# A change to a kernel

A Trainium2 kernel in Tile. Each change is traced through the code before it is run; then its result is given, and at the end why.

## The inputs

From the reference program:

~~~python
D_MODEL = 1024
BATCH = 1
SEQ = 1024
DEPTH = 2
DEC_BATCH = 8
DEC_SEQ = 1
PAST_LEN = 4096
PAGE_SIZE = 128
N_META = 16
N_A_LAYERS = DEPTH // 2
N_B_LAYERS = DEPTH - N_A_LAYERS
NORM_EPS = 1e-6
GDN_HEADS = 8
GDN_DK = 128
GDN_DV = 128
GDN_CONV = 4
GDN_CHUNK = 64
GDN_KEY = GDN_HEADS * GDN_DK
GDN_VAL = GDN_HEADS * GDN_DV
GDN_QKV = 2 * GDN_KEY + GDN_VAL
GDN_IN = GDN_QKV + GDN_VAL + 2 * GDN_HEADS
MLA_HEADS = 8
MLA_Q_LORA = 384
MLA_KV_LORA = 256
MLA_NOPE = 128
MLA_ROPE = 64
MLA_V = 128
MLA_SCALE = 1.0 / math.sqrt(MLA_NOPE + MLA_ROPE)
ROPE_THETA = 10000.0
Q_BLOCK = 128
D_FF = 2816
FFN_CONV = 3
kernel_name = 'yoco_gdn_mla_convffn_step'
~~~

The reference program's inputs, by name, type and shape:

~~~text
x_prompt: float32 [1, 1024, 1024]
x_sample: float32 [8, 1, 1024]
state_delta_S: float32 [1, 8, 8, 128, 128]
state_delta_conv: float32 [1, 8, 3, 3072]
state_ffn_conv: float32 [2, 8, 2, 5632]
cache_kv_latent: float32 [320, 128, 256]
cache_k_rope: float32 [320, 128, 64]
page_table: int32 [8, 32]
meta_tokens: float32 [16, 1024]
a_norm_pre: float32 [1, 1024]
a_norm_post: float32 [1, 1024]
a_w_in: float32 [1, 1024, 4112]
a_conv_w: float32 [1, 4, 3072]
a_log: float32 [1, 8]
a_dt_bias: float32 [1, 8]
a_out_norm: float32 [1, 128]
a_w_out: float32 [1, 1024, 1024]
kv_norm: float32 [1024]
kv_w_a: float32 [1024, 320]
kv_a_norm: float32 [256]
kv_w_uk: float32 [256, 8, 128]
kv_w_uv: float32 [256, 8, 128]
b_norm_pre: float32 [1, 1024]
b_norm_post: float32 [1, 1024]
b_w_q_a: float32 [1, 1024, 384]
b_q_a_norm: float32 [1, 384]
b_w_q_b: float32 [1, 384, 1536]
b_w_out: float32 [1, 1024, 1024]
f_norm_pre: float32 [2, 1024]
f_norm_post: float32 [2, 1024]
f_w_up: float32 [2, 1024, 5632]
f_conv_w: float32 [2, 3, 5632]
f_conv_b: float32 [2, 5632]
f_w_down: float32 [2, 2816, 1024]
~~~

## The kernel

This version passes the check below. Parts that the changes do not touch are left out, as marked.

~~~python
import heapq
import math
from contextlib import ExitStack
import numpy as np
import concourse.bass as bass
import concourse.tile as tile
from concourse import mybir
from concourse._compat import with_exitstack
F32 = mybir.dt.float32
F32R = mybir.dt.float32r
I32 = mybir.dt.int32
AF = mybir.ActivationFunctionType
ALU = mybir.AluOpType
AX = mybir.AxisListType
PSUM = bass.MemoryType.PSUM
DRAM = bass.MemoryType.DRAM
P = 128
D = 1024
KT = D // P
NS = 8
NM = 16
SEQ = 1024
NP = NM + SEQ
T = NS + NP
CH = [(0, 280), (280, 384), (664, 384)]
# ... lines 26 to 28 left out
H = 8
QKV = 3072
C = 116
NCK = 9
PADT = C * NCK
FF = 2816
NFT = FF // P
# ... lines 36 to 48 left out
def tile_step(ctx: ExitStack, tc: tile.TileContext, I, O, stop=None):
    nc = tc.nc
    V, A, G, PE, SP = nc.vector, nc.scalar, nc.gpsimd, nc.tensor, nc.sync
# ... lines 52 to 55 left out
    cp = ctx.enter_context(tc.tile_pool(name="const", bufs=1))
    xs_ = {}
    def open_x(nm, order=(0, 2, 1)):
        es = ExitStack()
        xp = es.enter_context(tc.tile_pool(name=nm, bufs=1, side="right", reuse_waits="tile"))
        xs_["es"] = es
        hl = {}
        for c in order:
            for x in "hl":
                hl[x, c] = xp.tile([P, KT, CH[c][1]], F32R, name=f"{nm}{x}{c}")
        return [hl["h", c] for c in range(3)], [hl["l", c] for c in range(3)]
    def open_acc():
        es = ExitStack()
        xp = es.enter_context(tc.tile_pool(name="acc", bufs=1, side="right", reuse_waits="tile"))
        xs_["acc"] = es
        return [xp.tile([P, KT, n], F32, name=f"acc{c}") for c, (_, n) in enumerate(CH)]
    dp = ctx.enter_context(tc.tile_pool(name="scratch", bufs=1, space=DRAM))
    wg = ctx.enter_context(tc.tile_pool(name="w", bufs=2, side="right"))
    ug = ctx.enter_context(tc.tile_pool(name="u", bufs=3, side="right"))
    mg = ctx.enter_context(tc.tile_pool(name="mm", bufs=2, space=PSUM))
    def utile(nm):
        return ug.tile([P, 388], F32, tag="u", name=nm)
    def mtile(nm):
        return mg.tile([P, 512], F32, tag="mm", name=nm)
    epst = cp.tile([P, 1], F32, name="epst")
    G.memset(epst, EPS)
    def rsqrt(dst, src, scale, n=P):
        A.activation(dst, src, AF.Ln, bias=epst[:n], scale=scale)
        A.activation(dst, dst, AF.Exp, scale=-0.5)
    ident = cp.tile([P, P], F32, name="ident")
    SP.dma_start(ident, I["c_ident"])
    ones = cp.tile([P, P], F32, name="ones")
    G.memset(ones, 1.0)
    xh, xl = open_x("xa", ORD)
    x_d = dp.tile([P, KT, T], F32, name="x_d")
    RS = cp.tile([P, T], F32, name="RS")
    vec = cp.tile([P, 80], F32, name="vec")
    vcol = {}
    fcv = cp.tile([P, 2, 4, 2 * NFT], F32, name="fcv")
    acv = cp.tile([P, 96], F32, name="acv")
    def load_tokens(xt, bi):
        if bi == 0:
            SP.dma_start(xt[0:NS, :], I["x_sample"].rearrange("b o d -> (b o) d"))
            SP.dma_start(xt[NS:NS + NM, :], I["meta_tokens"])
        else:
            SP.dma_start(xt, I["x_prompt"][0, 128 * (bi - 1):128 * bi, :])
    def act_set():
        tc.keep_in_program_order(A.preload_act_table_set("natural_log_exp_and_others"))
    def silu(*ts):
        for t in ts:
# ... lines 106 to 143 stand in the diff
            rsqrt(ss[:n], ss[:n], 1.0 / D, n)
            V.tensor_scalar(xt[:n], xt[:n], ss[:n], None, op0=ALU.mult)
# ... lines 146 to 152 stand in the diff
                V.tensor_tensor(xl[c][:, 4 * hf:4 * hf + 4, o:o + n], px[:, :, :n],
                                xh[c][:, 4 * hf:4 * hf + 4, o:o + n], op=ALU.subtract)
    def vc(nm, k=0):
        return vec[:, vcol[nm] + k:vcol[nm] + k + 1]
    def wsplit(pool, st, kt, m, fold, tag, out=None):
        if fold is not None:
            fo = vec[:, vcol[fold]:vcol[fold] + kt]
            G.tensor_tensor(st, st, bc(fo, [P, kt, m]), op=ALU.mult)
        if out is None:
            hi = pool.tile([P, KT * P], F32R, tag=tag + "h", name="wh")
            lo = pool.tile([P, KT * P], F32R, tag=tag + "l", name="wl")
        else:
            hi, lo = out(), out()
        hi, lo = (t[:, :kt * m].rearrange("p (k m) -> p k m", k=kt) for t in (hi, lo))
        A.copy(hi, st)
        V.tensor_tensor(lo, st, hi, op=ALU.subtract)
        return hi, lo
    def wprep(pool, src, kt, m, fold=None, tag="w", out=None):
        st = pool.tile([P, KT * P], F32, tag=tag + "s", name="ws", bufs=1)[:, :kt * m].rearrange("p (k m) -> p k m", k=kt)
        SP.dma_start(st, src)
        return wsplit(pool, st, kt, m, fold, tag, out)
    def mm3(ps, wh, wl, ah, al, start, stop):
        PE.matmul(ps, wh, ah, start=start, stop=False)
        PE.matmul(ps, wh, al, start=False, stop=False)
        PE.matmul(ps, wl, ah, start=False, stop=stop)
    def proj(ps, wh, wl, c):
        for k in range(KT):
            mm3(ps, wh[:, k, :], wl[:, k, :], xh[c][:, k, :], xl[c][:, k, :], k == 0, k == KT - 1)
    def stat(pp, aps, n, dst, dim):
        sm = utile("st_sum")
        for k, a in enumerate(aps):
            sq = utile("st_sq") if k else sm
            A.activation(sq[:, :n], a, AF.Square)
            if k:
                V.tensor_tensor(sm[:, :n], sm[:, :n], sq[:, :n], op=ALU.add)
        ps = pp("st_ps")
        PE.matmul(ps[:, :n], ones, sm[:, :n], start=True, stop=True)
        rsqrt(dst, ps[:, :n], 1.0 / dim)
    def boundary(pp, wide, c, wname, split=True, halves=False, store=False):
        t0, n = CH[c]
# ... lines 193 to 195 left out
        def add_sq(sm, k):
            sq = wide("sq") if k else sm
            A.activation(pair(sq), a_[:, k:k + 2, :], AF.Square)
            if k:
                V.tensor_tensor(sm[:, :2 * n], sm[:, :2 * n], sq[:, :2 * n], op=ALU.add)
        def finish(sm, out):
# ... lines 202 to 205 left out
            rsqrt(out, ps[:, :n], 1.0 / D)
        def residual(k):
            ts = wide("xr")
            ts = [(pair(ts[0]), slice(k, k + 2))] if len(ts) == 1 else [(t[:, :n], k + j) for j, t in enumerate(ts)]
            for t, ks in ts:
                if halves:
                    G.tensor_tensor(t, xh[c][:, ks, :], xl[c][:, ks, :], op=ALU.add)
# ... lines 213 to 215 left out
        r = utile("st_r")
        sm = wide("s0")
        for k in range(0, KT, 2):
            add_sq(sm, k)
        finish(sm, r[:, :n])
        for k in range(0, KT, 2):
            res = residual(k)
            V.tensor_tensor(a_[:, k:k + 2, :], a_[:, k:k + 2, :], r[:, :n].unsqueeze(1).to_broadcast([P, 2, n]), op=ALU.mult)
            for j in range(2):
                V.scalar_tensor_tensor(a_[:, k + j, :], a_[:, k + j, :], vc(wname, k + j), res[j],
                                       op0=ALU.mult, op1=ALU.add)
# ... lines 227 to 229 left out
        for k in range(0, KT, 2):
            A.copy(xh[c][:, k:k + 2, :], a_[:, k:k + 2, :])
            add_sq(sm, k)
            G.tensor_tensor(xl[c][:, k:k + 2, :], a_[:, k:k + 2, :], xh[c][:, k:k + 2, :], op=ALU.subtract)
# ... lines 234 to 236 left out
    def outp(w, src_d, groups, pool, p0, p1, first=False, skip=0, ob=4):
        def span(c):
            t0, n = CH[c]
            return (t0, n, 0) if c else (t0 + skip, n - skip, skip)
        def prep(g):
            return [wprep(wg, w[P * h:P * h + P, :].rearrange("p (k m) -> p k m", m=P), KT, P, out=out) for h, out in g]
        yield p0
        nxt = None
        tot, q0 = sum(len(g) for g in groups), p0
        for gi, g in enumerate(groups):
            ws = nxt or prep(g)
            dq = (p1 - p0) * len(g) / tot
            for ci, c in enumerate(ORD):
                t0, n, s = span(c)
                yield q0 + dq * ci / 3.0
                hl = []
                for h, _ in g:
                    t = utile("of")
                    SP.dma_start(t[:, :n], src_d[h][:, t0:t0 + n])
                    oh, ol = (pool.tile([P, 384], F32R, tag="og" + x, name="og" + x, bufs=ob)[:, :n] for x in "hl")
                    A.copy(oh, t[:, :n])
                    V.tensor_tensor(ol, t[:, :n], oh, op=ALU.subtract)
                    hl.append((oh, ol))
                for m in range(KT):
                    yield q0 + dq * (8 * ci + m) / 24.0
                    ps = mtile("psop")
                    for i in range(len(g)):
                        mm3(ps[:, :n], ws[i][0][:, m, :], ws[i][1][:, m, :], hl[i][0], hl[i][1], i == 0, i == len(g) - 1)
                    a = acc[c][:, m, s:]
                    if first and gi == 0:
                        A.copy(a, ps[:, :n])
                    else:
                        V.tensor_tensor(a, a, ps[:, :n], op=ALU.add)
                    if ci == 1 and m == 0 and gi + 1 < len(groups):
                        nxt = prep(groups[gi + 1])
            q0 += dq
    def dump(nm):
        with tc.tile_pool(name="dump", bufs=1) as pool:
            for c, (t0, n) in enumerate(CH):
                tt = pool.tile([P, KT, 384], F32, name="dumpt")
                V.tensor_tensor(tt[:, :, :n], xh[c], xl[c], op=ALU.add)
                SP.dma_start(O[nm][:, :, t0:t0 + n], tt[:, :, :n])
    og_d = [dp.tile([P, T], F32, name=f"og_d{h}") for h in range(H)]
    gcd = dp.tile([NCK * H, C], F32, name="gcd")
    egd = dp.tile([NS, H], F32, name="egd")
    ud = [dp.tile([4 * NCK, 32, 32], F32, name=f"ud{i}") for i in range(2)]
    xd = [dp.tile([4 * NCK, 32, 32], F32, name=f"xd{i}") for i in range(2)]
    LC = 32 + NP
# ... lines 285 to 294 stand in the diff
    bt = gp.tile([C, NCK, H], F32, name="bt")
    nbt = gp.tile([C, NCK, H], F32, name="nbt")
    gc = gp.tile([C, NCK, H], F32, name="gc")
    egc = gp.tile([C, NCK, H], F32, name="egc")
    etl = gp.tile([C, NCK, H], F32, name="etl")
    eg8 = gp.tile([NS, H], F32, name="eg8")
    neg8 = gp.tile([NS, H], F32, name="neg8")
    be8 = gp.tile([NS, H], F32, name="be8")
    egB = gp.tile([P, NS, H], F32, name="egB")
    X = gp.tile([C, NCK, C], F32, name="X")
    Tt = gp.tile([P, NCK, 64], F32, name="Tt")
    kqz = gp.tile([P, NS * 64], F32, name="kqz")
# ... lines 307 to 338 stand in the diff
            A.activation(tmp, tmp, AF.Exp)
# ... lines 340 to 359 stand in the diff
        A.activation(eg8, eg8, AF.Exp)
        V.tensor_scalar(neg8, eg8, -1.0, None, op0=ALU.mult)
        SP.dma_start(egd, eg8)
        SP.dma_start(egB, egd.rearrange("s h -> (s h)").partition_broadcast(P))
        ps1 = psA.tile([P, NCK, H], F32, tag="g", name="psgc")
        PE.matmul(ps1[:C], triu, gt, start=True, stop=True)
        V.tensor_copy(gc, ps1[:C])
        ps1 = psS.tile([P, NCK, H], F32, tag="s", name="psgl")
        PE.matmul(ps1[:C], ones[:C, :C], gt, start=True, stop=True)
        V.tensor_tensor(etl, ps1[:C], gc, op=ALU.subtract)
        A.activation(etl, etl, AF.Exp)
        A.activation(egc, gc, AF.Exp)
        A.activation(bt, ps[:C, :, 8:16], AF.Sigmoid)
        A.activation(be8, ps8[:NS, 8:16], AF.Sigmoid)
        act_set()
# ... lines 375 to 386 stand in the diff
        tiles += [(h, 0), (h, 1), (h, 2)] + ([(h - 1, 3)] if h else [])
    tiles.append((H - 1, 3))
    prepped = {}
    def prep(n):
        if n < len(tiles) and n not in prepped:
# ... lines 392 to 445 stand in the diff
        return t[:, 32 + C * k:32 + C * k + C]
    def sum_sq(dst, ps, g):
        sq = rp.tile([C, P], F32, tag="sq", name="sq")
        for i in range(3):
            A.activation(sq, ps[:C, i, :], AF.Square, accum_out=dst[:, 3 * g + i:3 * g + i + 1])
    def chunks(h, p0, p1):
        pos = lambda f: p0 + (p1 - p0) * f
        yield pos(0.0)
        hd = heads[h]
        qt, kt, vt = hd["q"], hd["k"], hd["v"]
        ps = psA.tile([P, 3, P], F32, tag="g", name="pscs")
        for ti in range(3):
            PE.transpose(ps[:11, ti, :], hd["cs"][:, ti, :], ident)
        csT = rp.tile([11, 3, P], F32, tag="qkv8", name="csT")
        A.copy(csT, ps[:11])
        SP.dma_start(O["s_delta_conv"][0, :, 2, :].rearrange("s (t c) -> s t c", t=3)[:, :, P * h:P * h + P], csT[0:8])
        SP.dma_start(O["p_delta_conv"][0, 0].rearrange("s (t c) -> s t c", t=3)[:, :, P * h:P * h + P], csT[8:11])
        ps = psA.tile([P, 3, P], F32, tag="g", name="psq8")
        for i, t in enumerate((qt, kt, vt)):
            PE.transpose(ps[:NS, i, :], t[:, 0:29:4], ident)
        qkv8 = hd["qkv8"] = rp.tile([NS, 3, P], F32, tag="qkv8", name="qkv8")
        A.copy(qkv8, ps[:NS])
        E = hd["E"] = hp.tile([C, NCK, C], F32, tag="E", name="E", bufs=2)
        KG = hp.tile([C, NCK, P], F32, tag="KG", name="KG")
        KL = hd["KL"] = hp.tile([C, NCK, P], F32, tag="KL", name="KL", bufs=2)
        U = hp.tile([C, NCK, C], F32, tag="U", name="U")
        ssk = rp.tile([C, NCK], F32, tag="ssk", name="ssk")
        ssq = rp.tile([C, NCK], F32, tag="ssq", name="ssq")
        egl = hd["egl"] = rp.tile([P, NCK], F32, tag="egl", name="egl")
        GCs = []
        for g in range(3):
            gs = slice(3 * g, 3 * g + 3)
            yield pos(0.02 + 0.10 * g)
            GC = rp.tile([P, 3, C], F32, tag="GC", name="GC", bufs=3)
            GCs.append(GC)
            SP.dma_start(GC, gcd.rearrange("(k h) c -> h k c", h=H)[h, gs, :].partition_broadcast(P))
            for i in range(3):
                k = 3 * g + i
                V.tensor_scalar(E[:, k, :], GC[:C, i, :], gc[:, k, h:h + 1], 0.0, op0=ALU.subtract, op1=ALU.min)
            A.activation(E[:, gs, :], E[:, gs, :], AF.Exp)
            G.tensor_tensor(E[:, gs, :], E[:, gs, :], triu.unsqueeze(1).to_broadcast([C, 3, C]), op=ALU.mult)
            A.activation(GC, GC, AF.Exp)
            G.tensor_copy(egl[:, gs], GC[:, :, C - 1])
            ps = psA.tile([P, 3, P], F32, tag="g", name="pstr")
            for i in range(3):
                PE.transpose(ps[:C, i, :], ck(kt, 3 * g + i), ident)
            sum_sq(ssk, ps, g)
            rk = rp.tile([C, 3], F32, tag="rk", name="rk")
            rsqrt(rk, ssk[:, gs], 1.0, C)
            Kh = rp.tile([C, 3, P], F32, tag="Kh", name="Kh")
            V.tensor_tensor(Kh, ps[:C], bc(rk, [C, 3, P]), op=ALU.mult)
            yield pos(0.05 + 0.10 * g)
            ps = psA.tile([P, 3, C], F32, tag="g", name="pskt")
            for i in range(3):
                PE.transpose(ps[:, i, :], Kh[:, i, :], ident[:C, :C])
            A.copy(kt[:, 32 + 3 * C * g:32 + 3 * C * (g + 1)], ps.rearrange("p a b -> p (a b)"))
            yield pos(0.08 + 0.10 * g)
            ps = psA.tile([P, 3, C], F32, tag="g", name="pskk")
            for i in range(3):
                PE.matmul(ps[:C, i, :], ck(kt, 3 * g + i), ck(kt, 3 * g + i), start=True, stop=True)
            for i in range(3):
                k = 3 * g + i
                V.scalar_tensor_tensor(U[:, k, :], ps[:C, i, :], bt[:, k, h:h + 1], E[:, k, :], op0=ALU.mult, op1=ALU.mult)
            G.tensor_tensor(KG[:, gs, :], Kh, bc(egc[:, gs, h], [C, 3, P]), op=ALU.mult)
            G.tensor_tensor(KL[:, gs, :], Kh, bc(etl[:, gs, h], [C, 3, P]), op=ALU.mult)
        yield pos(0.32)
        uds, xds = ud[h % 2], xd[h % 2]
        u4 = uds.rearrange("(b k) i j -> b i k j", b=4)
        for b, (b0, b1) in enumerate(BB):
            SP.dma_start(u4[b, :b1 - b0, :, :b1 - b0], U[b0:b1, :, b0:b1])
        ins = hp.tile([3 * NI, 32, 32], F32, tag="ins", name="ins")
        for q in range(3):
            SP.dma_start(ins[NI * q:NI * q + NI], uds)
        xs = rp.tile([3 * NI, 11, 32], F32, tag="xs", name="xs", bufs=1)
        SP.dma_start(xs, I["c_eye3"])
        for g in range(3):
            gs = slice(3 * g, 3 * g + 3)
            yield pos(0.33 + 0.04 * g)
            ps = psA.tile([P, 3, P], F32, tag="g", name="pstq")
            for i in range(3):
                PE.transpose(ps[:C, i, :], ck(qt, 3 * g + i), ident)
            sum_sq(ssq, ps, g)
            ps = psA.tile([P, 3, C], F32, tag="g", name="psqk")
            for i in range(3):
                PE.matmul(ps[:C, i, :], ck(kt, 3 * g + i), ck(qt, 3 * g + i), start=True, stop=True)
            V.tensor_tensor(E[:, gs, :], ps[:C], E[:, gs, :], op=ALU.mult)
            q3 = qt[:, 32 + 3 * C * g:32 + 3 * C * (g + 1)]
            G.tensor_tensor(q3, q3, GCs[g].rearrange("p a b -> p (a b)"), op=ALU.mult)
        frq = hd["frq"] = rp.tile([C, NCK], F32, tag="frq", name="frq")
        frq2 = hd["frq2"] = rp.tile([C, NCK], F32, tag="frq2", name="frq2")
        rsqrt(frq, ssq, 1.0, C)
        V.tensor_scalar(frq, frq, DKS, None, op0=ALU.mult)
        V.tensor_tensor(frq2, frq, frq, op=ALU.mult)
        Vt = hd["Vt"] = hp.tile([C, NCK, P], F32, tag="Vt", name="Vt")
        for g in range(3):
            ps = psA.tile([P, 3, P], F32, tag="g", name="psv")
            for i in range(3):
                PE.transpose(ps[:C, i, :], ck(vt, 3 * g + i), ident)
            A.copy(Vt[:, 3 * g:3 * g + 3, :], ps[:C])
        for j in range(31):
            yield pos(0.46 + 0.14 * j / 31)
            m, nr = 31 - j, j // 3 + 1
            tm = rp.tile([3 * NI, 176], F32, tag="tm", name="tm")
            t3 = tm[:, :nr * m].rearrange("p (k i) -> p k i", i=m)
# ... lines 550 to 612 left out
    def recur(h, p0, p1):
        pos = lambda f: p0 + (p1 - p0) * f
        yield pos(0.0)
        hd = heads[h]
        qt, E, uB, KL, wT = hd["q"], hd["E"], hd["Vt"], hd["KL"], hd["wT"]
        frq, frq2, egl, qkv8 = hd["frq"], hd["frq2"], hd["egl"], hd["qkv8"]
        S = None
        Ss = hp.tile([P, NS, P], F32, tag="Ss", name="Ss")
        SP.dma_start(Ss, I["state_delta_S"][0, :, h].rearrange("s k v -> k s v"))
        for g in range(3):
            gs = slice(3 * g, 3 * g + 3)
            pso = psB.tile([P, 3, P], F32, tag="o", name="pso")
            for i in range(3):
                yield pos(0.7 * (3 * g + i) / 9)
# ... lines 627 to 629 left out
                else:
                    p1_ = psS.tile([P, P], F32, tag="s", name="p1")
                    PE.matmul(p1_[:C, :], wT[:, k, :], S, start=True, stop=True)
                    PE.matmul(pso[:C, i, :], ck(qt, k), S, start=True, stop=False)
                    vn = rp.tile([C, P], F32, tag="vn", name="vn")
                    V.scalar_tensor_tensor(vn, p1_[:C, :], nbt[:, k, h:h + 1], uB[:, k, :], op0=ALU.mult, op1=ALU.add)
                p2 = psS.tile([P, P], F32, tag="s", name="p2")
                PE.matmul(p2, KL[:, k, :], vn, start=True, stop=True)
                PE.matmul(pso[:C, i, :], E[:, k, :], vn, start=(S is None), stop=True)
                Sn = rp.tile([P, P], F32, tag="S", name="S")
                if S is None:
                    A.copy(Sn, p2)
                else:
                    V.scalar_tensor_tensor(Sn, S, egl[:, k:k + 1], p2, op0=ALU.mult, op1=ALU.add)
                S = Sn
            f = rp.tile([C, 3], F32, tag="f", name="f")
            sq = rp.tile([C, P], F32, tag="sq", name="sqo")
# ... lines 647 to 651 left out
            on = rp.tile([C, 3, P], F32, tag="on", name="on", bufs=1)
            V.tensor_tensor(on, pso[:C], bc(f, [C, 3, P]), op=ALU.mult)
            ps = psB.tile([P, 3 * C], F32, tag="o", name="psot")
            for i in range(3):
                PE.transpose(ps[:, C * i:C * i + C], on[:, i, :], ident[:C, :C])
            n = 3 * C if g < 2 else NP - 6 * C
            o0 = NS + 3 * C * g
            og = rp.tile([P, 3 * P], F32, tag="on", name="og", bufs=1)
            V.scalar_tensor_tensor(og[:, :n], ps[:, :n], vc("a_out"), hd["z"][:, o0:o0 + n], op0=ALU.mult, op1=ALU.mult)
            SP.dma_start(og_d[h][:, o0:o0 + n], og[:, :n])
        SP.dma_start(O["p_delta_S"][0, 0, h], S)
        yield pos(0.72)
        sq = rp.tile([NS, 2, P], F32, tag="sq8", name="sq8", bufs=1)
        s2 = rp.tile([NS, 2], F32, tag="s28", name="s28")
# ... lines 666 to 670 left out
        yield pos(0.75)
        ps = psB.tile([P, 2, NS], F32, tag="o", name="ps8t")
        for i in range(2):
            PE.transpose(ps[:, i, :], qkv8[:, i, :], ident[:NS, :NS])
        V.tensor_copy(kqz[:, 0:65 * 7 + 1:65], ps[:, 1, :])
        V.tensor_copy(kqz[:, 32:32 + 65 * 7 + 1:65], ps[:, 0, :])
        yield pos(0.78)
        p8 = psS.tile([P, P], F32, tag="s", name="p8")
        for s in range(NS):
            PE.matmul(p8[:64, :], kqz[:, 64 * s:64 * s + 64], Ss[:, s, :], start=(s == 0), stop=(s == NS - 1))
        vn = rp.tile([NS, P], F32, tag="vn", name="vn8")
        V.scalar_tensor_tensor(vn, p8[0:NS, :], neg8[:, h:h + 1], qkv8[:, 2, :], op0=ALU.mult, op1=ALU.add)
# ... lines 683 to 685 left out
        vr = hp.tile([P, NS, P], F32, tag="ins", name="vr")
        SP.dma_start(vr, vd.rearrange("s v -> (s v)").partition_broadcast(P).rearrange("p (s v) -> p s v", s=NS))
        o8 = rp.tile([NS, P], F32, tag="vn", name="o8")
        A.activation(o8, p8[32:32 + NS, :], AF.Copy)
        V.tensor_scalar(o8, o8, eg8[:, h:h + 1], None, op0=ALU.mult)
        qk = rp.tile([NS, 1], F32, tag="qk8", name="qk8")
        V.tensor_tensor(sq[:, 0, :], qkv8[:, 0, :], qkv8[:, 1, :], op=ALU.mult)
        V.tensor_reduce(qk, sq[:, 0, :], axis=AX.X, op=ALU.add)
        V.scalar_tensor_tensor(o8, vn, qk, o8, op0=ALU.mult, op1=ALU.add)
        A.activation(sq[:, 0, :], o8, AF.Square, accum_out=qk)
        rsqrt(qk, qk, 1.0 / P, NS)
        V.tensor_scalar(o8, o8, qk, None, op0=ALU.mult)
        yield pos(0.85)
        ps = psB.tile([P, NS], F32, tag="o", name="pso8")
        PE.transpose(ps, o8, ident[:NS, :NS])
        og8 = rp.tile([P, NS], F32, tag="og8", name="og8")
        V.scalar_tensor_tensor(og8, ps, vc("a_out"), hd["z"][:, 0:NS], op0=ALU.mult, op1=ALU.mult)
        SP.dma_start(og_d[h][:, 0:NS], og8)
        for s in range(NS):
            if s % 2 == 0:
                yield pos(0.9 + 0.01 * s)
            V.tensor_scalar(vr[:, s, :], vr[:, s, :], kqz[:, 65 * s:65 * s + 1], None, op0=ALU.mult)
            V.scalar_tensor_tensor(Ss[:, s, :], Ss[:, s, :], egB[:, s, h:h + 1], vr[:, s, :], op0=ALU.mult, op1=ALU.add)
        SP.dma_start(O["s_delta_S"][0, :, h].rearrange("s k v -> k s v"), Ss)
    def merge(*streams):
        q = []
        for i, g in enumerate(streams):
            q.append((next(g), i, g))
        heapq.heapify(q)
        while q:
            _, i, g = heapq.heappop(q)
            try:
                heapq.heappush(q, (next(g), i, g))
            except StopIteration:
# ... lines 720 to 726 stand in the diff
        merge(*streams)
    def tail_a():
        nonlocal acc, ogp
        yield 0.3
        xs_["es"].close()
        acc = open_acc()
        ogp = esr.enter_context(tc.tile_pool(name="ogt", bufs=4, side="right", reuse_waits="tile"))
        yield from outp(w, og_d, (((0, None), (1, None)), ((2, wxt), (3, wxt))), ogp, 0.3, 1.0, True)
    def wxt():
        return ogp.tile([P, D], F32R, tag="wx", name="wx", bufs=4)
    def tail_b():
        for bi, (t0, n) in enumerate(BLK):
            yield 0.05 + 0.4 * bi / 9
            xt = zp.tile([P, T], F32, tag="z", name="xt", bufs=2)[:, :D]
            load_tokens(xt, bi)
            for k0 in range(0, KT, 3):
                q = min(3, KT - k0)
                px = psA.tile([P, 3, P], F32, tag="g", name="pxr")
                for k in range(q):
                    PE.transpose(px[:, k, :n], xt[:n, (k0 + k) * P:(k0 + k + 1) * P], ident[:n, :n])
                xo = utile("xo")[:, :3 * P].rearrange("p (a b) -> p a b", a=3)
                A.copy(xo[:, :q, :n], px[:, :q, :n])
                SP.dma_start(x_d[:, k0:k0 + q, t0:t0 + n], xo[:, :q, :n])
    acc = ogp = None
    esr = ExitStack()
    w = I["a_w_out"][0]
    merge(inproj(len(tiles) - 1, len(tiles), 0, 0.3), chunks(H - 1, 0, 1), recur(H - 2, 0, 1), tail_a())
    merge(recur(H - 1, 0, 1), tail_b(), outp(w, og_d, (((4, None), (5, None)),), ogp, 0.1, 1.0))
    if stop == "og":
        esr.close()
        xs_["acc"].close()
        es.close()
        for h in range(H):
            SP.dma_start(O["dbg"][h], og_d[h])
# ... lines 761 to 763 left out
    es.close()
    xh, xl = open_x("xf")
    def boundaries(wname):
        with ExitStack() as es:
            bp = es.enter_context(tc.tile_pool(name="bnd", bufs=1, reuse_waits="tile"))
            xp = es.enter_context(tc.tile_pool(name="bxr", bufs=2, reuse_waits="tile"))
            stp = es.enter_context(tc.tile_pool(name="bst", bufs=2, space=PSUM, reuse_waits="tile"))
            def wide(nm):
                if nm == "xr":
                    return [xp.tile([P, 768], F32, tag=nm, name=nm)]
                return bp.tile([P, 768], F32, tag=nm, name=nm, bufs=1 if nm[1].isdigit() else 2)
            for c in ORD:
                boundary(lambda nm: stp.tile([P, 512], F32, tag="st", name=nm), wide, c, wname, store=(c == 0))
    boundaries("a_post")
    if stop == "xa":
        dump("dbg")
        xs_["es"].close()
        xs_["acc"].close()
        return
    def ffn(l, last):
        GR = 2
        NG = NFT // GR
        with ExitStack() as es:
            def pool(nm, bufs, **kw):
                return es.enter_context(tc.tile_pool(name=nm, bufs=bufs, reuse_waits="tile", **kw))
            gp = pool("fg", 2 * GR)
# ... lines 790 to 793 left out
            dnp = pool("fdn", 4, space=PSUM)
            stp = pool("fst", 2, space=PSUM)
            LW = 24 + NP
            stT = fp.tile([P, 2 * NFT, 16], F32, name="fstT")
            for g in range(0, 2 * NFT, 8):
                q = min(8, 2 * NFT - g)
                srow = fup.tile([16, 8 * P], F32, tag=f"y{g // 8 % 2}", name="fsrow", bufs=1)
                SP.dma_start(srow[:, :P * q], I["state_ffn_conv"][l, :, :, P * g:P * (g + q)].rearrange("s r c -> (s r) c"))
                ps = stp.tile([P, 512], F32, tag="tr", name="fpst")
                for j in range(q):
                    PE.transpose(ps[:, 16 * j:16 * j + 16], srow[:, P * j:P * j + P], ident[:16, :16])
                V.tensor_copy(stT[:, g:g + q, :], ps[:, :16 * q].rearrange("p (a b) -> p a b", b=16))
            SP.dma_start(O["s_ffn_conv"][l, :, 0, :], I["state_ffn_conv"][l, :, 1, :])
            def up_begin(tl):
                wh, wl = wprep(wg, I["f_w_up"][l, :, P * tl:P * tl + P].rearrange("(k p) m -> p k m", p=P), KT, P,
                               fold=f"f_pre{l}")
                u = fup.tile([P, 26 + NP], F32, tag="u", name="fu")
                us = u[:, 0:24].rearrange("p (s r) -> p s r", r=3)
                G.tensor_copy(us[:, :, 0:2], stT[:, tl, :].rearrange("p (s r) -> p s r", r=2))
                G.memset(u[:, 24:26], 0.0)
                return wh, wl, u, us
            def up_mm(st, c):
                wh, wl, u, us = st
                t0, n = CH[c]
                ps = mtile("fps")
                proj(ps[:, :n], wh, wl, c)
                if c == 0:
                    V.tensor_tensor(us[:, :, 2], ps[:, 0:NS], RS[:, 0:NS], op=ALU.mult)
# ... lines 822 to 824 left out
            def up_end(st, tl, cs, slot):
                wh, wl, u, us = st
                G.tensor_copy(cs[:, slot, 0:8], us[:, :, 2])
                G.tensor_copy(cs[:, slot, 8:10], u[:, 24 + NP:26 + NP])
                y = fup.tile([P, LW], F32, tag=f"y{slot // GR}", name="fy", bufs=1)
                A.activation(y, u[:, 0:LW], AF.Identity, scale=fcv[:, l, 0, tl:tl + 1], bias=fcv[:, l, 3, tl:tl + 1])
                for j in range(1, 3):
                    V.scalar_tensor_tensor(y, u[:, j:j + LW], fcv[:, l, j, tl:tl + 1], y, op0=ALU.mult, op1=ALU.add)
# ... lines 833 to 905 left out
            for g in range(NG):
                cs = sp.tile([P, 2 * GR, 10], F32, tag="cs", name="fcs")
# ... lines 908 to 940 left out
    es = ExitStack()
    ukr = es.enter_context(tc.tile_pool(name="mlas", bufs=1, reuse_waits="tile"))
# ... lines 943 to 961 left out
    mp = emp.enter_context(tc.tile_pool(name="mla", bufs=1, reuse_waits="tile"))
# ... lines 963 to 973 left out
    def rope(u, t0, n, tmp=utile):
# ... lines 975 to 980 left out
    with ExitStack() as e2:
        trp = e2.enter_context(tc.tile_pool(name="kvtr", bufs=3, space=PSUM, reuse_waits="tile"))
        stp = e2.enter_context(tc.tile_pool(name="kvst", bufs=2, space=PSUM, reuse_waits="tile"))
# ... lines 984 to 986 left out
        def lat_begin(j):
# ... lines 988 to 992 left out
            src = wkv[:, :, P * j:P * j + P] if j < 2 else \
# ... lines 994 to 1006 left out
                V.scalar_tensor_tensor(a, a, vc("kv_a", m), r[:, :n], op0=ALU.mult, op1=ALU.mult)
# ... lines 1008 to 1025 left out
                V.scalar_tensor_tensor(qal[:, m, t0:t0 + n], a, vc("b_qa", m), qah[:, m, t0:t0 + n], op0=ALU.mult, op1=ALU.subtract)
# ... lines 1027 to 1042 left out
        for bi, (t0, n) in enumerate(BLK):
            c = [i for i, (a, m) in enumerate(CH) if a <= t0 < a + m][0]
            o = t0 - CH[c][0]
            pt = trp.tile([P, 3 * P], F32, tag="tr", name="kvt")
# ... lines 1047 to 1059 left out
    with ExitStack() as e2:
        ap = e2.enter_context(tc.tile_pool(name="at", bufs=2, reuse_waits="tile"))
        sp = e2.enter_context(tc.tile_pool(name="ats", bufs=3, reuse_waits="tile"))
        scp = e2.enter_context(tc.tile_pool(name="atsc", bufs=2, space=PSUM, reuse_waits="tile"))
        opp = e2.enter_context(tc.tile_pool(name="ato", bufs=2, space=PSUM, reuse_waits="tile"))
# ... lines 1065 to 1072 left out
        def heads_in(h, p0, p1):
            hd = at[h]
            even = h % 2 == 0
            units = []
            def weights():
# ... lines 1078 to 1086 left out
                pt = mtile("ukt")
                for k in range(2):
                    PE.transpose(pt[:, P * k:P * k + P], st[:, 3 + k, :], ident)
                hd["ukT"] = sp.tile([P, 256], F32, tag="ukT", name="ukT", bufs=2)
                A.copy(hd["ukT"], pt[:, :256])
                hd["qnh"] = ap.tile([P, T], F32R, tag="qnh", name="qnh")
                hd["qnl"] = ap.tile([P, T], F32R, tag="qnl", name="qnl")
                hd["knh"] = ap.tile([P, T], F32R, tag="knh", name="knh")
                hd["knl"] = ap.tile([P, T], F32R, tag="knl", name="knl")
# ... lines 1096 to 1098 left out
            def q_mm(k0, c):
                t0, n = CH[c]
                wh, wl = hd["w"]
# ... lines 1102 to 1127 left out
            def keys(c):
                t0, n = CH[c]
                wh, wl = hd["w"]
# ... lines 1131 to 1161 left out
        def attend():
# ... lines 1163 to 1193 left out
                pp = sp.tile([C, NP], F32, tag="P", name="P")
# ... lines 1195 to 1203 left out
            def mix(h, i, k4, st):
# ... lines 1205 to 1207 left out
                pt = mtile("ptr")[:, :4 * C].rearrange("p (a b) -> p a b", a=4)
# ... lines 1209 to 1256 left out
    with ExitStack() as e2:
        dc = e2.enter_context(tc.tile_pool(name="dc", bufs=1, reuse_waits="tile"))
        krp = e2.enter_context(tc.tile_pool(name="dkr", bufs=2, reuse_waits="tile"))
        cpg = e2.enter_context(tc.tile_pool(name="dcp", bufs=4, reuse_waits="tile"))
        ogp = e2.enter_context(tc.tile_pool(name="ogt", bufs=8, reuse_waits="tile"))
        sp = e2.enter_context(tc.tile_pool(name="ds", bufs=2, reuse_waits="tile"))
        trp = e2.enter_context(tc.tile_pool(name="dtr", bufs=3, space=PSUM, reuse_waits="tile"))
        scp = e2.enter_context(tc.tile_pool(name="dsc", bufs=2, space=PSUM, reuse_waits="tile"))
        pvp = e2.enter_context(tc.tile_pool(name="dpv", bufs=1, space=PSUM, reuse_waits="tile"))
# ... lines 1266 to 1272 left out
        def cache_unit(b, gp):
# ... lines 1274 to 1281 left out
            for gg in range(2):
                pt = dtr("dkt")
# ... lines 1284 to 1287 left out
            for k in range(2):
                yield
                cT = sp.tile([P, 4, 512], F32, tag="cT", name="cT")
                for gg in range(2):
                    for hf in range(2):
                        pt = dtr("dct_")
# ... lines 1294 to 1316 left out
            pt = dtr("dpt")
# ... lines 1318 to 1330 left out
            nm = sp.tile([P, 1], F32, tag="nm", name="nm")
# ... lines 1332 to 1466 left out
def kernel(**inputs):
# ... lines 1468 to 1472 left out
    I, O, feed = {}, {}, {}
    for n, a in arrays.items():
        feed[f"in_{n}_dram"] = a
        I[n] = nc.dram_tensor(f"in_{n}_dram", a.shape, mybir.dt.from_np(a.dtype), kind="ExternalInput").ap()
    for n, shape in _OUTS:
        O[n] = nc.dram_tensor(f"out_{n}_dram", shape, F32, kind="ExternalOutput").ap()
# ... lines 1479 to 1482 left out
~~~

## The check

Each version is built for the chip and then run in the instruction-level simulator with its race detector on. The run must end, and the outputs must be finite and agree with the reference within bounds. A version can fail by a data race, a semaphore race, a deadlock, NaN or inf, wrong values, a read of memory that it has not written, or a refusal by the build. The simulator fills memory that was never written with NaN and refuses most reads of bytes that still belong to an earlier tile. Tile gives a tile its slot at its first write; tiles of one tag take their slots in the order in which the code first writes them, while other ready work may be reordered; a deadlock over slots is found when the kernel is built.

## Change 1, to the kernel above

~~~diff
--- before.py
+++ after.py
@@ -106,38 +106,33 @@
             A.activation(t, t, AF.Silu)
         act_set()
     A.preload_act_table_set("natural_log_exp_and_others")
-    with tc.tile_pool(name="init", bufs=2) as ip, tc.tile_pool(name="initps", bufs=2, space=PSUM) as ipp:
+    with tc.tile_pool(name="init", bufs=2, reuse_waits="tile") as ip, \
+            tc.tile_pool(name="initps", bufs=2, space=PSUM, reuse_waits="tile") as ipp:
         rows = ip.tile([P, P], F32, name="rows", bufs=1)
-        r = 0
-        for nm, ap, k in [
-            ("a_pre", I["a_norm_pre"][0], 8), ("a_post", I["a_norm_post"][0], 8), ("kv", I["kv_norm"], 8),
-            ("b_pre", I["b_norm_pre"][0], 8), ("b_post", I["b_norm_post"][0], 8),
-            ("f_pre0", I["f_norm_pre"][0], 8), ("f_pre1", I["f_norm_pre"][1], 8),
-            ("f_post0", I["f_norm_post"][0], 8), ("f_post1", I["f_norm_post"][1], 8),
-            ("a_out", I["a_out_norm"][0], 1), ("b_qa", I["b_q_a_norm"][0], 3), ("kv_a", I["kv_a_norm"], 2),
-        ]:
-            SP.dma_start(rows[r:r + k, :], ap.rearrange("(k p) -> k p", p=P))
-            vcol[nm] = r
-            r += k
-        pt = ipp.tile([P, P], F32, name="pt")
-        PE.transpose(pt[:, :r], rows[:r, :], ident[:r, :r])
-        V.tensor_copy(vec[:, :r], pt[:, :r])
         arow = ip.tile([96, P], F32, name="arow", bufs=1)
-        SP.dma_start(arow, I["a_conv_w"][0].rearrange("j (t p) -> (j t) p", p=P))
-        pt = ipp.tile([P, P], F32, name="pt")
-        PE.transpose(pt[:, :96], arow, ident[:96, :96])
-        V.tensor_copy(acv, pt[:, :96])
-        for l in range(2):
-            for j in range(4):
-                frow = ip.tile([2 * NFT, P], F32, name="frow")
-                src = I["f_conv_w"][l, j] if j < 3 else I["f_conv_b"][l]
-                SP.dma_start(frow, src.rearrange("(t p) -> t p", p=P))
-                pt = ipp.tile([P, P], F32, name="pt")
-                PE.transpose(pt[:, :2 * NFT], frow, ident[:2 * NFT, :2 * NFT])
-                V.tensor_copy(fcv[:, l, j, :], pt[:, :2 * NFT])
+        def params():
+            r = 0
+            for nm, ap, k in [
+                ("a_pre", I["a_norm_pre"][0], 8), ("a_post", I["a_norm_post"][0], 8), ("kv", I["kv_norm"], 8),
+                ("b_pre", I["b_norm_pre"][0], 8), ("b_post", I["b_norm_post"][0], 8),
+                ("f_pre0", I["f_norm_pre"][0], 8), ("f_pre1", I["f_norm_pre"][1], 8),
+                ("f_post0", I["f_norm_post"][0], 8), ("f_post1", I["f_norm_post"][1], 8),
+                ("a_out", I["a_out_norm"][0], 1), ("b_qa", I["b_q_a_norm"][0], 3), ("kv_a", I["kv_a_norm"], 2),
+            ]:
+                A.dma_start(rows[r:r + k, :], ap.rearrange("(k p) -> k p", p=P))
+                vcol[nm] = r
+                r += k
+            A.dma_start(arow, I["a_conv_w"][0].rearrange("j (t p) -> (j t) p", p=P))
+            pt = ipp.tile([P, 2, P], F32, name="pt", bufs=1)
+            PE.transpose(pt[:, 0, :r], rows[:r, :], ident[:r, :r])
+            V.tensor_copy(vec[:, :r], pt[:, 0, :r])
+            PE.transpose(pt[:, 1, :96], arow, ident[:96, :96])
+            V.tensor_copy(acv, pt[:, 1, :96])
         for bi, (t0, n) in enumerate(BLK):
-            xt = ip.tile([P, D], F32, name="xt", bufs=3)
+            xt = ip.tile([P, D], F32, name="xt", bufs=4)
             load_tokens(xt, bi)
+            if bi == 1:
+                params()
             sqt = ip.tile([P, D], F32, name="sqt", bufs=1)
             ss = ip.tile([P, 1], F32, name="ss")
             A.activation(sqt[:n], xt[:n], AF.Square, accum_out=ss[:n])
@@ -146,7 +141,7 @@
             c = [i for i, (a, m) in enumerate(CH) if a <= t0 < a + m][0]
             o = t0 - CH[c][0]
             for hf in range(2):
-                px = ipp.tile([P, 4, P], F32, name="px", bufs=3)
+                px = ipp.tile([P, 4, P], F32, name="px", bufs=4)
                 for k in range(4):
                     PE.transpose(px[:, k, :n], xt[:n, (4 * hf + k) * P:(4 * hf + k + 1) * P], ident[:n, :n])
                 A.copy(xh[c][:, 4 * hf:4 * hf + 4, o:o + n], px[:, :, :n])
@@ -285,10 +280,10 @@
     BB = [(0, 32), (32, 64), (64, 96), (96, C)]
     NI = 4 * NCK
     es = ExitStack()
-    gp = es.enter_context(tc.tile_pool(name="gconst", bufs=1))
-    psA = es.enter_context(tc.tile_pool(name="gps", bufs=3, space=PSUM))
-    psS = es.enter_context(tc.tile_pool(name="gsq", bufs=2, space=PSUM))
-    psB = es.enter_context(tc.tile_pool(name="gso", bufs=1, space=PSUM))
+    gp = es.enter_context(tc.tile_pool(name="gconst", bufs=1, reuse_waits="tile"))
+    psA = es.enter_context(tc.tile_pool(name="gps", bufs=3, space=PSUM, reuse_waits="tile"))
+    psS = es.enter_context(tc.tile_pool(name="gsq", bufs=2, space=PSUM, reuse_waits="tile"))
+    psB = es.enter_context(tc.tile_pool(name="gso", bufs=1, space=PSUM, reuse_waits="tile"))
     triu = gp.tile([C, C], F32, name="triu")
     SP.dma_start(triu, I["c_triu"])
     stT = gp.tile([P, 24, 24], F32, name="stT")
@@ -307,32 +302,43 @@
     G.memset(X, 0.0)
     G.memset(Tt, 0.0)
     G.memset(kqz, 0.0)
-    with tc.tile_pool(name="gab", bufs=1) as ab:
+    zp = es.enter_context(tc.tile_pool(name="gz", bufs=2, reuse_waits="tile"))
+    hp = es.enter_context(tc.tile_pool(name="ghead", bufs=1, reuse_waits="tile"))
+    rp = es.enter_context(tc.tile_pool(name="ggrp", bufs=2, reuse_waits="tile"))
+    for g in range(6):
+        srow = hp.tile([24, 512], F32, tag="KL", name="srow", bufs=2)
+        SP.dma_start(srow, I["state_delta_conv"][0, :, :, 512 * g:512 * g + 512].rearrange("s r c -> (s r) c"))
+        ps = psA.tile([P, 512], F32, tag="g", name="psst")
+        for j in range(4):
+            PE.transpose(ps[:, 24 * j:24 * j + 24], srow[:, P * j:P * j + P], ident[:24, :24])
+        V.tensor_copy(stT[:, 4 * g:4 * g + 4, :], ps[:, :96].rearrange("p (a b) -> p a b", b=24))
+    SP.dma_start(O["s_delta_conv"][0, :, 0:2, :], I["state_delta_conv"][0, :, 1:3, :])
+    def gates():
+        yield 0.05
         for i in range(2):
             SP.dma_start(ud[i].rearrange("a b c -> a (b c)"), X[:NI].rearrange("p a b -> p (a b)")[:, 0:1024])
-        gmask = ab.tile([C, NCK, H], F32, name="gmask")
+        scr = hp.tile([P, NCK * C], F32, tag="U", name="gscr")
+        def part(o, n, w):
+            return scr[:n, o:o + w]
+        def gtile(o):
+            return part(72 * o, C, 72).rearrange("p (a b) -> p a b", b=H)
+        gmask = gtile(0)
         SP.dma_start(gmask, I["c_gmask"])
-        dtb = ab.tile([P, H], F32, name="dtb")
+        dtb = part(288, P, H)
         SP.dma_start(dtb, I["a_dt_bias"][0].partition_broadcast(P))
-        nea = ab.tile([P, H], F32, name="nea")
+        nea = part(296, P, H)
         SP.dma_start(nea, I["a_log"][0].partition_broadcast(P))
         A.activation(nea, nea, AF.Exp)
         V.tensor_scalar(nea, nea, -1.0, None, op0=ALU.mult)
-        abT = ab.tile([2 * H, NS + PADT], F32, name="abT")
+        abT = hp.tile([2 * H, NS + PADT], F32, tag="KG", name="abT")
         G.memset(abT[:, T:], 0.0)
-        wh, wl = wprep(ab, I["a_w_in"][0, :, 4096:4112].rearrange("(k p) m -> p k m", p=P), KT, 16, fold="a_pre", tag="ab")
+        wh, wl = wprep(wg, I["a_w_in"][0, :, 4096:4112].rearrange("(k p) m -> p k m", p=P), KT, 16, fold="a_pre",
+                       out=lambda: hp.tile([P, KT * 16], F32R, tag="E", name="wab", bufs=2))
         for c, (t0, n) in enumerate(CH):
-            ps = mtile("psab")
+            yield 0.25 + 0.15 * c
+            ps = psA.tile([P, 512], F32, tag="g", name="psab")
             proj(ps[:16, :n], wh, wl, c)
             A.copy(abT[:, t0:t0 + n], ps[:16, :n])
-        for g in range(6):
-            srow = ab.tile([24, 512], F32, tag="srow", name="srow", bufs=2)
-            SP.dma_start(srow, I["state_delta_conv"][0, :, :, 512 * g:512 * g + 512].rearrange("s r c -> (s r) c"))
-            ps = psA.tile([P, 512], F32, tag="g", name="psst")
-            for j in range(4):
-                PE.transpose(ps[:, 24 * j:24 * j + 24], srow[:, P * j:P * j + P], ident[:24, :24])
-            V.tensor_copy(stT[:, 4 * g:4 * g + 4, :], ps[:, :96].rearrange("p (a b) -> p a b", b=24))
-        SP.dma_start(O["s_delta_conv"][0, :, 0:2, :], I["state_delta_conv"][0, :, 1:3, :])
         def softplus_g(g, x, tmp):
             V.tensor_scalar(tmp, x, -1.0, None, op0=ALU.mult)
             V.tensor_tensor(tmp, tmp, x, op=ALU.min)
@@ -340,20 +346,21 @@
             V.tensor_scalar(tmp, tmp, 1.0, None, op0=ALU.add)
             A.activation(tmp, tmp, AF.Ln)
             V.scalar_tensor_tensor(g, x, 0.0, tmp, op0=ALU.max, op1=ALU.add)
-        gt = ab.tile([C, NCK, H], F32, name="gt")
+        yield 0.6
+        gt = gtile(1)
         ps = psA.tile([P, NCK, 16], F32, tag="g", name="psabt")
         for k in range(NCK):
             PE.transpose(ps[:C, k, :], abT[:, NS + C * k:NS + C * k + C], ident[:16, :16])
         ps8 = psA.tile([P, 16], F32, tag="g", name="psab8")
         PE.transpose(ps8[:NS, :], abT[:, 0:NS], ident[:16, :16])
-        xa = ab.tile([C, NCK, H], F32, name="xa")
-        tmp = ab.tile([C, NCK, H], F32, name="abtmp")
+        xa = gtile(2)
+        tmp = gtile(3)
         V.tensor_tensor(xa, ps[:C, :, 0:8], dtb[:C].unsqueeze(1).to_broadcast([C, NCK, H]), op=ALU.add)
         softplus_g(gt, xa, tmp)
         V.tensor_tensor(gt, gt, nea[:C].unsqueeze(1).to_broadcast([C, NCK, H]), op=ALU.mult)
         V.tensor_tensor(gt, gt, gmask, op=ALU.mult)
-        x8 = ab.tile([NS, H], F32, name="x8")
-        t8 = ab.tile([NS, H], F32, name="t8")
+        x8 = part(304, NS, H)
+        t8 = part(312, NS, H)
         V.tensor_tensor(x8, ps8[:NS, 0:8], dtb[:NS], op=ALU.add)
         softplus_g(eg8, x8, t8)
         V.tensor_tensor(eg8, eg8, nea[:NS], op=ALU.mult)
@@ -375,12 +382,19 @@
         V.tensor_scalar(nbt, bt, -1.0, None, op0=ALU.mult)
         ps = psA.tile([P, C], F32, tag="g", name="psgct")
         PE.transpose(ps[:NCK * H, :], gc.rearrange("c k h -> c (k h)"), ident[:C, :C])
-        gcT = ab.tile([NCK * H, C], F32, name="gcT")
+        gcT = part(320, NCK * H, C)
         V.tensor_copy(gcT, ps[:NCK * H, :])
         SP.dma_start(gcd, gcT)
-    zp = es.enter_context(tc.tile_pool(name="gz", bufs=2))
-    hp = es.enter_context(tc.tile_pool(name="ghead", bufs=1))
-    rp = es.enter_context(tc.tile_pool(name="ggrp", bufs=2))
+    def late_params():
+        for l in range(2):
+            for j in range(4):
+                yield 0.3 + 0.08 * (4 * l + j)
+                frow = rp.tile([2 * NFT, P], F32, tag="tm", name="frow")
+                src = I["f_conv_w"][l, j] if j < 3 else I["f_conv_b"][l]
+                SP.dma_start(frow, src.rearrange("(t p) -> t p", p=P))
+                pt = psA.tile([P, 2 * NFT], F32, tag="g", name="pfr")
+                PE.transpose(pt, frow, ident[:2 * NFT, :2 * NFT])
+                V.tensor_copy(fcv[:, l, j, :], pt)
     heads = [{} for _ in range(H)]
     tiles = []
     for h in range(H):
@@ -392,54 +406,59 @@
             h, ti = tiles[n]
             col = 1024 * ti + P * h
             prepped[n] = wprep(wg, I["a_w_in"][0, :, col:col + P].rearrange("(k p) m -> p k m", p=P), KT, P, fold="a_pre")
+    live = {}
     def inproj(n0, n1, p0, p1):
-        for n in range(n0, n1):
+        units = [(n, c) for n in range(n0, n1) for c in range(3)]
+        if n0 == 0:
+            units = [(n, c) for c in range(3) for n in range(2)] + units[6:]
+        for i, (n, c) in enumerate(units):
             h, ti = tiles[n]
             hd = heads[h]
             tl = 8 * ti + h
-            last = None
-            for c, (t0, m) in enumerate(CH):
-                yield p0 + (p1 - p0) * (3 * (n - n0) + c) / (3.0 * (n1 - n0))
-                if c == 0:
-                    prep(n)
-                    wh, wl = prepped.pop(n)
-                    if ti == 3:
-                        z = hd["z"] = zp.tile([P, T], F32, tag="z", name="z", bufs=2)
-                    else:
-                        if ti == 0:
-                            hd["cs"] = rp.tile([P, 3, 11], F32, tag="cs", name="cs")
-                        cs = hd["cs"]
-                        y = hd["qkv"[ti]] = hp.tile([P, 32 + PADT], F32, tag="qkv", name="qkv"[ti], bufs=6)
-                ps = mtile("psu")
-                proj(ps[:, :m], wh, wl, c)
-                if c == 0:
-                    prep(n + 1)
+            t0, m = CH[c]
+            yield p0 + (p1 - p0) * i / len(units)
+            if c == 0:
+                prep(n)
                 if ti == 3:
-                    A.copy(z[:, t0:t0 + m], ps[:, :m])
-                    if c == 2:
-                        silu(z)
-                    continue
-                u = utile("u")
-                if c == 0:
-                    us = u[:, 0:32].rearrange("p (s r) -> p s r", r=4)
-                    G.tensor_copy(us[:, :, 0:3], stT[:, tl, :].rearrange("p (s r) -> p s r", r=3))
-                    G.memset(u[:, 32:35], 0.0)
-                    V.tensor_copy(us[:, :, 3], ps[:, 0:NS])
-                    A.copy(u[:, 35:35 + m - NS], ps[:, NS:m])
-                    G.tensor_copy(cs[:, ti, 0:8], us[:, :, 3])
-                    L, o = 32 + m - NS, 0
+                    y = hd["z"] = zp.tile([P, T], F32, tag="z", name="z", bufs=2)
                 else:
-                    G.tensor_copy(u[:, 0:3], last)
-                    A.copy(u[:, 3:3 + m], ps[:, :m])
-                    L, o = m, 24 + t0
-                last = u[:, L:L + 3]
+                    if ti == 0:
+                        hd["cs"] = rp.tile([P, 3, 11], F32, tag="cs", name="cs")
+                    y = hd["qkv"[ti]] = hp.tile([P, 32 + PADT], F32, tag="qkv", name="qkv"[ti], bufs=6)
+                live[n] = prepped.pop(n) + (y, None)
+            wh, wl, y, last = live[n]
+            ps = mtile("psu")
+            proj(ps[:, :m], wh, wl, c)
+            if c == 0:
+                prep(n + 1)
+            if ti == 3:
+                A.copy(y[:, t0:t0 + m], ps[:, :m])
                 if c == 2:
-                    G.tensor_copy(cs[:, ti, 8:11], last)
-                A.activation(y[:, o:o + L], u[:, 0:L], AF.Copy, scale=acv[:, tl:tl + 1])
-                for j in range(1, 4):
-                    V.scalar_tensor_tensor(y[:, o:o + L], u[:, j:j + L], acv[:, 24 * j + tl:24 * j + tl + 1], y[:, o:o + L],
-                                           op0=ALU.mult, op1=ALU.add)
-            if ti < 3:
+                    silu(y)
+                continue
+            cs = hd["cs"]
+            u = utile("u")
+            if c == 0:
+                us = u[:, 0:32].rearrange("p (s r) -> p s r", r=4)
+                G.tensor_copy(us[:, :, 0:3], stT[:, tl, :].rearrange("p (s r) -> p s r", r=3))
+                G.memset(u[:, 32:35], 0.0)
+                V.tensor_copy(us[:, :, 3], ps[:, 0:NS])
+                A.copy(u[:, 35:35 + m - NS], ps[:, NS:m])
+                G.tensor_copy(cs[:, ti, 0:8], us[:, :, 3])
+                L, o = 32 + m - NS, 0
+            else:
+                G.tensor_copy(u[:, 0:3], last)
+                A.copy(u[:, 3:3 + m], ps[:, :m])
+                L, o = m, 24 + t0
+            last = u[:, L:L + 3]
+            live[n] = wh, wl, y, last
+            if c == 2:
+                G.tensor_copy(cs[:, ti, 8:11], last)
+            A.activation(y[:, o:o + L], u[:, 0:L], AF.Copy, scale=acv[:, tl:tl + 1])
+            for j in range(1, 4):
+                V.scalar_tensor_tensor(y[:, o:o + L], u[:, j:j + L], acv[:, 24 * j + tl:24 * j + tl + 1], y[:, o:o + L],
+                                       op0=ALU.mult, op1=ALU.add)
+            if c == 2:
                 silu(y[:, :LC])
                 G.memset(y[:, LC:], 0.0)
     def ck(t, k):
@@ -720,7 +739,9 @@
                 pass
     for h in range(H):
         streams = [inproj(4 * h - (h > 0), 4 * h + 3, 0, 1)]
-        if h > 0:
+        if h == 0:
+            streams += [gates(), late_params()]
+        else:
             streams.append(chunks(h - 1, 0, 1))
         if h > 1:
             streams.append(recur(h - 2, 0, 0.8))
~~~

### Trace

1. Hunks in order.
 - Init: both pools get `reuse_waits="tile"`. Parameter rows move into `params()`, issued from ACT at `bi == 1`; `pt` becomes one [P,2,P] tile; `frow` leaves; `xt` goes from 3 to 4 bufs.
 - `px` goes from 3 to 4 bufs.
 - `gconst`, `gps`, `gsq` and `gso` get `reuse_waits="tile"`.
 - `zp`, `hp` and `rp` open earlier. The `srow` loop moves ahead and uses tag "KL". `gates()` replaces pool `gab`, with scratch in tags "U", "KG" and "E", and `ws` in `wg`.
 - gt, xa, tmp, x8, t8 and gcT become slices of `gscr`.
 - `late_params()` fills `fcv` through tags "tm" and "g".
 - `inproj` walks (tile, chunk) units and interleaves tiles 0 and 1 for h=0; `live` keeps the state.
 - The h=0 merge gains the streams `gates()` and `late_params()`.

2. PSUM count. Init: mm 2 + pt 1 + px 4 = 7 banks of 8. pt takes 2·128·4 = 1024 B and px 4·128·4 = 2048 B, one bank each. Afterwards mm 2 + psA 3 + psS 2 + psB 1 = 8, as before. `psab` [P,512] fills exactly one bank. It fits.

3. `pt` is shared by two transposes. Could PE write `pt[:, 1, :96]` while V reads `pt[:, 0, :r]` in the same bank? The Trainium skill says such a collision raises an error and must be guarded per bank. Both are accesses of one tile, and Tile orders any two engines on one bank within a tensor. These two transposes accumulate nothing, so clearing bits harms no one. r = 9·8+1+3+2 = 78, inside `rows` and inside `vec`'s 80 columns. Closed.

4. Who reads `vec`, `acv`, `vcol` and `fcv` before they are written? `params()` runs in the second trip of the `BLK` loop. The printed body of that loop uses `ss`, `xt`, `xh` and `xl`, not `vc`; lines left out of the diff there are few. The first fold `a_pre` is in `wprep`, from `gates` or `prep(0)`, both after the loop. `acv` is first read in `inproj`. `fcv` is read in `up_end`, far behind. `late_params` yields 0.3 to 0.3+0.08·7 = 0.86, and `merge` drains every stream, so all eight (l, j) slices are written.

5. SBUF for init: xt grows by 4096 B and frow drops 2·512 B, about 3 KiB more. The right side holds about 67 KiB of x, 20 KiB of w and 5 KiB of u; nothing is near the limit. In the main phase `gab` disappears and its tiles sit in existing tags.

6. Shapes of borrowed tags. srow takes 512 words against KL's 1152. gscr takes 1044 against U's 9·116 = 1044. abT takes 8+1044 = 1052 against KG's 1152. Each wab takes 128 against E's 1044, with `bufs=2` for hi and lo together. frow takes 128 against tm's 176. All fit.

7. Overlap inside `gscr`: gmask 0–72, gt 72–144, xa 144–216, tmp 216–288, dtb 288–296, nea 296–304, x8 304–312, t8 312–320, gcT 320–436. They are disjoint. dtb and nea are written on all 128 partitions before `dtb[:C]` and `nea[:NS]`. gcT has 72 partitions, written by `V.tensor_copy(gcT, ps[:NCK * H, :])` before its DMA. abT's columns 1048–1052 come from the memset and 0–1048 from the three chunk copies (280, 384, 384). No unwritten read.

8. Merge positions for h=0. Nine units lie at i/9: (0,c0) 0, (1,c0) .111, (0,c1) .222, (1,c1) .333, (0,c2) .444, (1,c2) .556, (2,c0) .667, (2,c1), (2,c2). gates yields at .05, .25, .40, .55 and .6.

9. Weight slots, the sharpest question. wh and wl have 2 slots and ws has 1. Unit (0,c0) preps tiles 0 and 1. gates at .05 takes the third ws, which needs only tile 1's split; its outputs go to "E". Unit (1,c0) calls `prep(n + 1)` = prep(2), whose `A.copy(hi, st)` needs tile 0's wh slot. That slot is still read by `proj` at (0,c1) and (0,c2), later in the code. Does this lock up? A blocked first write does not stop other ready work, and those matmuls need xh and xl, mm slots, and ACT copies into u, none of which needs tile 2's weights.

10. Could an ordered ACT instruction close that cycle? `act_set` uses `tc.keep_in_program_order`. If its preload must follow prep(2)'s copy, then the first preload after prep(2) is in `silu` of (0,c2), at .444. The code has already issued `proj` (0,c2) before it, and that proj needs only PSUM freed by earlier u copies. So hi2 can be written, then the preload runs. The gates preload comes at .6, after (1,c2). prep(3) at .667 needs tile 1's slot, whose last reader (1,c2) is also earlier. No cycle. ws for prep(2) is held until then, and the next ws is prep(3)'s.

11. The u ring, 3 slots, with `last` carried across interleaved tiles. u0=(0,c0), u1=(1,c0), u2=(0,c1) copies from u0; u3=(1,c1) takes u0's slot and copies from u1. u0 is freed by u2's read and its own V ops. u4=(0,c2) takes u1's slot after u3's read, and copies from u2; u5=(1,c2) takes u2's slot, freed by u4's read. At most two carries live, and each needed read precedes the reuse in the code. `L` is local to a unit, while `last` is stored in `live[n]`; `us` is used only under c == 0.

12. psA, 3 slots. In gates, psabt and psab8 stay live until the Sigmoids, psgc takes the third, and psgl uses psS. `psgct` comes after the Sigmoids, so psabt's slot frees. No yield lies between, so a pfr of `late_params` cannot come in there; pfr at .54 precedes psabt in order and needs only its frow. No lock.

13. Conv numerics. For c=0, L = 32+280−8 = 304, o=0; c=1, o = 24+280 = 304; c=2, o = 24+664 = 688, ending at 1072 = LC = 32+1040. This covers y without holes; silu and the tail memset come under c == 2. For ti == 3, silu follows chunk 2 as before. `cs` is set by tile 0's first unit before tile 1 reads `hd["cs"]`.

14. Moved dependencies. chunks(0) runs in the h=1 merge, after gates is fully issued, so gc, egc, etl, bt, nbt and gcd are written earlier in code; gcd is a DRAM tile, tracked. X is zeroed before gates sends it to ud. stT is filled before the merge. "E", "U", "KG" and "KL" are next claimed in chunks(0), behind their loans' last reads.

15. The `reuse_waits="tile"` option on more pools: its implementation is not printed, and passing pools already rely on it. The change keeps the nesting of pools, so no printed line shows a missing wait.

16. Forecast: a pass. The riskiest access is prep(2)'s write into tile 0's weight slot; it is closed because `proj(ps[:, :m], wh, wl, c)` for (0,c2) is issued ahead of the `silu` preload and depends on nothing behind that write. The remaining doubt is a slot or order deadlock, or the waits of the reused pools.

Verdict before the run: it passes the check (chance of passing: 82 in 100).

### Result

The version passed the check.

## Why change 1 passed

A near version read memory that it had not written, or went out of bounds:

~~~text
RuntimeError: Attempt to read data for sbuf tensor stT_345 (id: 49) accessed memory that's potentially conflicting with
  - rows_96 (line 111, id: 19)
  - arow_97 (line 112, id: 20)
~~~

From that version to this one:

~~~diff
--- before.py
+++ after.py
@@ -306,4 +306,12 @@
     hp = es.enter_context(tc.tile_pool(name="ghead", bufs=1, reuse_waits="tile"))
     rp = es.enter_context(tc.tile_pool(name="ggrp", bufs=2, reuse_waits="tile"))
+    for g in range(6):
+        srow = hp.tile([24, 512], F32, tag="KL", name="srow", bufs=2)
+        SP.dma_start(srow, I["state_delta_conv"][0, :, :, 512 * g:512 * g + 512].rearrange("s r c -> (s r) c"))
+        ps = psA.tile([P, 512], F32, tag="g", name="psst")
+        for j in range(4):
+            PE.transpose(ps[:, 24 * j:24 * j + 24], srow[:, P * j:P * j + P], ident[:24, :24])
+        V.tensor_copy(stT[:, 4 * g:4 * g + 4, :], ps[:, :96].rearrange("p (a b) -> p a b", b=24))
+    SP.dma_start(O["s_delta_conv"][0, :, 0:2, :], I["state_delta_conv"][0, :, 1:3, :])
     def gates():
         yield 0.05
@@ -323,13 +331,4 @@
         A.activation(nea, nea, AF.Exp)
         V.tensor_scalar(nea, nea, -1.0, None, op0=ALU.mult)
-        for g in range(6):
-            yield 0.1 + 0.025 * g
-            srow = hp.tile([24, 512], F32, tag="KL", name="srow", bufs=2)
-            SP.dma_start(srow, I["state_delta_conv"][0, :, :, 512 * g:512 * g + 512].rearrange("s r c -> (s r) c"))
-            ps = psA.tile([P, 512], F32, tag="g", name="psst")
-            for j in range(4):
-                PE.transpose(ps[:, 24 * j:24 * j + 24], srow[:, P * j:P * j + P], ident[:24, :24])
-            V.tensor_copy(stT[:, 4 * g:4 * g + 4, :], ps[:, :96].rearrange("p (a b) -> p a b", b=24))
-        SP.dma_start(O["s_delta_conv"][0, :, 0:2, :], I["state_delta_conv"][0, :, 1:3, :])
         abT = hp.tile([2 * H, NS + PADT], F32, tag="KG", name="abT")
         G.memset(abT[:, T:], 0.0)
~~~

The place most easily broken is `stT`. `inproj` reads it in its first unit: `G.tensor_copy(us[:, :, 0:3], stT[:, tl, :]...)` at position 0 with tl = 0, and again at 1/9 with tl = 8. Its only writer is `V.tensor_copy(stT[:, 4 * g:4 * g + 4, :], ...)`.

In the passing version the `srow` loop is plain code ahead of the merge, so all six groups are written, in code order, before any stream starts. Tile then orders the reads behind them.

In the near version that loop sat inside `gates()` behind `yield 0.1 + 0.025 * g`. `merge` takes the smallest position first, so the read of column 0 at 0 came before group 0 at 0.1. The read of column 8 at about 0.111 came before group 2 at 0.15. With no earlier write there is nothing for the read to wait on, and the slot is fixed only at a first write. The bytes could still count as those of `rows` and `arow` from the closed init pool, as the message says. It names `stT` as the tensor read but no instruction; the read at position 0 is the likely one.

The deciding rule is that `merge` position sets code order, which comes from the code, and that a read must follow its writer there. The slot rule is a stated rule of Tile.

On a chip. No chip run of this version is shown, and a pass in the simulator leaves that open.

The trace in hindsight. The forecast was right. Step 14 decided it with "stT is filled before the merge", the protection that the near version lacks, but without setting the read at position 0 against it. Step 16 instead called prep(2)'s weight slot the riskiest access; that slot did not deadlock.

Step 5 is false in "about 67 KiB of x": 2·8·1048·4 = 67,072 B, which is 65.5 KiB.

The pass settles, for this build and simulator run, the open doubts over slot deadlock and the wider use of `reuse_waits="tile"`. Step 10 guessed at how `keep_in_program_order` binds, and step 15 rested on an option whose code is not printed. Step 15's "keeps the nesting of pools" holds only for the pools that remain, since the change removes `gab`. Step 4 could have been firmer: the body of the `BLK` loop is printed whole, in the kernel and the diff together.

To carry over. When set-up code moves into a generator merged by position, compare the position of each write with that of the first read in every other stream; here a table read at position 0 needs its fill ahead of that read in code order, for example before the merge.
